# A change to a kernel

A Trainium2 kernel in Tile for eight cores. Each change is traced through the code before it is run; then its result is given, and at the end why.

## The inputs

From the reference program:

~~~python
D_MODEL = 1024
BATCH = 1
SEQ = 2048
DEPTH = 1
EXPAND = 2
D_MIX = EXPAND * D_MODEL
D_CONV = D_MIX // 2
D_LRU = D_MIX - D_CONV
N_CONV_HEADS = 8
N_LRU_HEADS = 16
LRU_HEAD_DIM = D_LRU // N_LRU_HEADS
SHORT_CONV_WIDTH = 3
LRU_CONV_WIDTH = 4
RG_LRU_C = 8.0
RMS_EPS = 1e-6
IN_COLS = 4 * D_CONV + 2 * D_LRU
kernel_name = "hymba_shortconv_rglru_hybrid"
_drawn_inputs = setup_float32
def setup_float32(seed: int = 0) -> dict:
    key = jax.random.key(0)
    ks = jax.random.split(key, 16)
    f32 = jnp.float32
    x = jax.random.normal(ks[0], (BATCH, SEQ, D_MODEL), f32)
    ln_g = 1.0 + 0.02 * jax.random.normal(ks[1], (D_MODEL,), f32)
    w_in = jax.random.normal(ks[2], (D_MODEL, IN_COLS), f32) * D_MODEL ** -0.5
    conv_w = jax.random.normal(ks[3], (SHORT_CONV_WIDTH, D_CONV), f32) * SHORT_CONV_WIDTH ** -0.5
    lru_conv_w = jax.random.normal(ks[4], (LRU_CONV_WIDTH, D_LRU), f32) * LRU_CONV_WIDTH ** -0.5
    lru_conv_b = 0.02 * jax.random.normal(ks[5], (D_LRU,), f32)
    w_a = jax.random.normal(ks[6], (N_LRU_HEADS, LRU_HEAD_DIM, LRU_HEAD_DIM), f32) * LRU_HEAD_DIM ** -0.5
    b_a = 0.02 * jax.random.normal(ks[7], (D_LRU,), f32)
    w_i = jax.random.normal(ks[8], (N_LRU_HEADS, LRU_HEAD_DIM, LRU_HEAD_DIM), f32) * LRU_HEAD_DIM ** -0.5
    b_i = 0.02 * jax.random.normal(ks[9], (D_LRU,), f32)
    a_init = jax.random.uniform(ks[10], (D_LRU,), f32, minval=0.9, maxval=0.999)
    lam = jnp.log(a_init) - jnp.log1p(-a_init)
    conv_out_g = 1.0 + 0.02 * jax.random.normal(ks[11], (D_CONV,), f32)
    lru_out_g = 1.0 + 0.02 * jax.random.normal(ks[12], (D_LRU,), f32)
    w_out = jax.random.normal(ks[13], (D_MIX, D_MODEL), f32) * D_MIX ** -0.5
    final_g = 1.0 + 0.02 * jax.random.normal(ks[14], (D_MODEL,), f32)
    return {"x": x, "ln_g": ln_g, "w_in": w_in, "conv_w": conv_w,
            "lru_conv_w": lru_conv_w, "lru_conv_b": lru_conv_b,
            "w_a": w_a, "b_a": b_a, "w_i": w_i, "b_i": b_i, "lam": lam,
            "conv_out_g": conv_out_g, "lru_out_g": lru_out_g,
            "w_out": w_out, "final_g": final_g}
def setup_float32(seed=0):
    import zlib
    import numpy as np
    out = dict(_drawn_inputs(seed))
    spreads = {}
    factors = {'ln_g': 2.87,
     'b_a': 8.0,
     'b_i': 8.0,
     'conv_out_g': 32.34,
     'lru_out_g': 32.691,
     'final_g': 8.26,
     'lru_conv_b': 3.058}
    for name, (base, spread) in spreads.items():
        noise = np.random.default_rng([zlib.crc32(name.encode()), seed]).standard_normal(out[name].shape)
        drawn = base * np.exp(spread * noise) if base else spread * noise
        out[name] = __import__('jax').numpy.asarray(drawn.astype(out[name].dtype))
    for name, factor in factors.items():
        out[name] = (out[name] * factor).astype(out[name].dtype)
    return out
def setup_inputs():
    return {k: jnp.asarray(v).astype(jnp.bfloat16) for k, v in setup_float32(0).items()}
~~~

## The kernel

This version passes the check below.

~~~python
from contextlib import ExitStack
import ml_dtypes
import numpy as np
import concourse.bass as bass
from concourse import mybir
from concourse.libnrt import PhysicalAddress, get_dma_mask_from_physical, logical_to_physical_core_id
ACT = mybir.ActivationFunctionType
ALU = mybir.AluOpType
AX = mybir.AxisListType
BF = mybir.dt.bfloat16
F32 = mybir.dt.float32
NLE = "natural_log_exp_and_others"
SILU = "silu_and_others"
ALL8 = [list(range(8))]
def input_shard_spec():
    return {"x": (None, ("core_a", "core_b", "hbm"), None)}
def constants():
    ca = np.zeros((128, 384), np.float32)
    ca[:, :128] = np.eye(128)
    ca[:, 128:256] = 1.0 / 128
    for h in range(2):
        ca[h * 64:h * 64 + 64, 256 + h * 64:320 + h * 64] = 1.0 / 64
    ct = np.zeros((8, 32), np.float32)
    for r in range(8):
        for i in range(8):
            ct[r, i] = 1.0 if (0 < i < r) else 0.0
            ct[r, 8 + i] = 0.0 if (i < r or i == 0) else 1.0
            ct[r, 16 + i] = 1.0 if i < r else 0.0
            ct[r, 24 + i] = 1.0 if i == r - 1 else 0.0
    return ca.astype(ml_dtypes.bfloat16), ct
def kernel(tc, ins, outs):
    nc = tc.nc
    pe, dve, act, pl, sp = nc.tensor, nc.vector, nc.scalar, nc.gpsimd, nc.sync
    ca, ct = constants()
    ca_d = nc.inline_tensor(ca, name="const_a")
    ct_d = nc.inline_tensor(ct, name="const_t")
    x2 = ins["x"].rearrange("b s d -> (b s) d")
    out2 = outs[0].rearrange("b s d -> (b s) d")
    w_in, w_out = ins["w_in"], ins["w_out"]
    with ExitStack() as st:
        E = mybir.EngineType
        st.enter_context(tc.manual_schedule(engines={E.PE, E.Activation, E.Pool, E.SP}))
        P = st.enter_context(tc.sbuf_pool(name="P", bufs=1))
        R = st.enter_context(tc.sbuf_pool(name="R", bufs=2))
        PS = st.enter_context(tc.psum_pool(name="PS", bufs=6))
        PG = st.enter_context(tc.psum_pool(name="PG", bufs=2))
        def T(name, shape, dt=BF, tag=None):
            return P.tile(shape, dt, name=name, tag=tag or name)
        def psum(name, dt=F32, n=512):
            return PS.tile([128, n], dt, name=name, tag="ps")
        def psg(name):
            return PG.tile([128, 512], F32, name=name, tag="pg")
        xt = [T(f"x{i}", [128, 1024]) for i in range(2)]
        cat = T("cat", [128, 384])
        lgr = T("lgr", [8, 128])
        rows = T("rows", [104, 128])
        sp.dma_start(out=xt[0][:], in_=x2[0:128, :])
        act.dma_start(out=xt[1][:], in_=x2[128:256, :])
        sp.dma_start(out=cat[:], in_=ca_d[:, :])
        act.dma_start(out=lgr[:], in_=ins["ln_g"].rearrange("(j p) -> j p", p=128))
        off = {}
        r0 = 0
        for nm, n in (("lam", 8), ("lru_conv_w", 32), ("lru_conv_b", 8), ("b_a", 8), ("b_i", 8), ("conv_w", 24),
                      ("conv_out_g", 8), ("lru_out_g", 8)):
            src = ins[nm]
            src = src.rearrange("k (j p) -> (k j) p", p=128) if len(src.shape) == 2 else src.rearrange("(j p) -> j p", p=128)
            pl.dma_start(out=rows[r0:r0 + n, :], in_=src)
            off[nm] = r0
            r0 += n
        wgc = T("wgc", [128, 4, 8, 256], tag="big0")
        wxl = T("wxl", [128, 4, 8, 256], tag="big1")
        wgl = T("wgl", [128, 4, 8, 256])
        wc1 = T("wc1", [128, 2, 8, 512])
        wcv = [[T(f"wc{q}{i}", [128, 8, 512]) for i in range(2)] if q != 1 else [wc1[:, 0], wc1[:, 1]] for q in range(3)]
        loads = []
        def after(ins, other):
            tc.add_manual_dep(ins.ins, other.ins.name,
                              mybir.DependencyInfo(mybir.DependencyClass.Sync, mybir.DependencyReason.DATA))
        def big_load(out, in_):
            ins = sp.dma_start(out=out, in_=in_)
            if len(loads) >= 3:
                after(ins, loads[-3])
            loads.append(ins)
        def wload(t, col, n):
            big_load(t, w_in[:, col:col + n].rearrange("(k p) c -> p k c", p=128))
        for p in range(4):
            wload(wgc[:, p], 3072 + 256 * p, 256)
        pid = sp.partition_id()
        tab = T("tab", [128, 32], F32)
        wload(wxl[:, 0], 4096, 256)
        sp.dma_start(out=tab[:], in_=ct_d[bass.ds(pid, 1), :].squeeze(0).partition_broadcast(128))
        wag = T("wag", [128, 8, 128])
        wig = T("wig", [128, 8, 128])
        zz = T("zz", [128, 512], tag="m1")
        dve.memset(zz[:], 0.0)
        dve.memset(wag[:].bitcast(mybir.dt.uint32), 0)
        dve.memset(wig[:].bitcast(mybir.dt.uint32), 0)
        for s in range(2):
            for w, t in (("w_a", wag), ("w_i", wig)):
                sp.dma_start(out=t[s * 64:(s + 1) * 64, :, s * 64:(s + 1) * 64],
                             in_=ins[w].rearrange("(j s) d e -> s d j e", s=2)[s])
        for p in range(1, 4):
            wload(wxl[:, p], 4096 + 256 * p, 256)
        fg = T("fg", [128, 1024])
        for i in range(2):
            for q, col in ((1, 1024), (2, 2048), (0, 0)):
                for c in range(2):
                    wload(wcv[q][i][:, :, 256 * c:256 * c + 256], col + 512 * i + 256 * c, 256)
        for p in range(4):
            wload(wgl[:, p], 5120 + 256 * p, 256)
        woa = T("woa", [128, 2, 4, 1024], tag="big0")
        wo = [woa[:, 0], woa[:, 1]] + [T(f"wo{i}", [128, 4, 1024])[:] for i in (2, 3)]
        def wo_load(i):
            for c in range(2):
                r = i * 512 + c * 256
                big_load(wo[i][:, 2 * c:2 * c + 2, :], w_out[r:r + 256, :].rearrange("(k p) d -> p k d", p=128))
        wo_load(0)
        wo_load(1)
        ident = cat[:, 0:128]
        act.preload_act_table_set(NLE)
        epst = T("epst", [128, 2], F32)
        dve.memset(epst[:, 0:1], 1e-6)
        dve.memset(epst[:, 1:2], 1e-18)
        warm = psg("warm")
        xT = T("xT", [128, 8, 260])
        ss = T("ss", [128, 8], F32)
        scr = T("scr", [128, 1024])
        xn = [T(f"xnn{i}", [128, 1024], tag=f"xn{i}") for i in range(2)]
        lng = T("lng", [128, 8], F32)
        def ln_stats(i):
            act.activation(scr[:, 0:512], xt[i][:, 0:512], ACT.Square, scale=1.0 / 32, accum_out=ss[:, 4 * i:4 * i + 1])
            dve.scalar_tensor_tensor(scr[:, 512:1024], xt[i][:, 512:1024], 1.0 / 1024, xt[i][:, 512:1024],
                                     ALU.mult, ALU.mult, accum_out=ss[:, 4 * i + 1:4 * i + 2])
            dve.tensor_scalar(ss[:, 4 * i + 1:4 * i + 2], ss[:, 4 * i + 1:4 * i + 2], 1e-6, None, ALU.add)
            act.activation(ss[:, 4 * i + 2:4 * i + 3], ss[:, 4 * i:4 * i + 1], ACT.Ln, bias=ss[:, 4 * i + 1:4 * i + 2])
            act.activation(ss[:, 4 * i + 3:4 * i + 4], ss[:, 4 * i + 2:4 * i + 3], ACT.Exp, scale=-0.5)
        tps = {}
        def ln_transpose(i):
            dve.tensor_scalar(xn[i][:], xt[i][:], ss[:, 4 * i + 3:4 * i + 4], None, ALU.mult)
            tp = tps[i] = PS.tile([128, 8, 128], BF, name="tp", tag="ps")
            for k in range(8):
                pe.transpose(tp[:, k, :], xn[i][:, k * 128:(k + 1) * 128], ident)
        def ln_evac(i):
            lo = 4 + i * 128
            tp = tps[i]
            for k0, k1 in ((0, 3), (3, 5)):
                dve.tensor_tensor(xT[:, k0:k1, lo:lo + 128], tp[:, k0:k1],
                                  lng[:, k0:k1].unsqueeze(2).to_broadcast([128, k1 - k0, 128]), ALU.mult)
            for k in (5, 6, 7):
                act.activation(xT[:, k, lo:lo + 128], tp[:, k, :], ACT.Copy, scale=lng[:, k:k + 1])
        def warm_up(n):
            for _ in range(n):
                pe.matmul(warm[:], lhsT=zz[:, 0:128], rhs=zz[:], start=True, stop=True)
        warm_up(9)
        ln_stats(0)
        pl0 = psg("pl0")
        pl0b = pl0[:].bitcast(BF)
        pe.transpose(pl0b[:, 0:8], lgr[:], ident[0:8, 0:8])
        dve.tensor_copy(lng[:], pl0b[:, 0:8])
        ln_stats(1)
        ln_transpose(0)
        warm_up(4)
        ln_transpose(1)
        warm_up(2)
        ln_evac(0)
        ln_evac(1)
        hx = T("hx", [128, 8, 4])
        dve.tensor_copy(hx[:], xT[:, :, 256:260])
        evh = T("evh", [128, 8, 32])
        with tc.collective(replica_groups=ALL8, shared_outs=[evh[:]], sems=1) as cc:
            inc = cc.remote_dma_broadcast_einops(evh[:], hx[:].rearrange("p k f -> p (k f)"), remote_sem=cc.sems[0],
                                                 repeat="R p f -> S p R f")
            cc.wait_inc(cc.sems[0], inc, acquire=[evh[:]])
        sgc = T("sgc", [128, 8, 256])
        gps = {}
        def g_mm(w, p, lo, n):
            for t in range(2):
                for k in range(8):
                    pe.matmul(gps[p][:, t * 256 + lo:t * 256 + lo + n], lhsT=w[:, p, k, t * 128:(t + 1) * 128],
                              rhs=xT[:, k, 4 + lo:4 + lo + n], start=(k == 0), stop=(k == 7))
        def g_silu(p, sg):
            act.activation(sg[:, 2 * p:2 * p + 2, :], gps[p][:].rearrange("p (t s) -> p t s", t=2), ACT.Silu)
        for p in range(2):
            gps[p] = psum("gps")
            g_mm(wgc, p, 0, 128)
        for p in range(2):
            g_mm(wgc, p, 128, 128)
        pp = psg("pp")
        ppb = pp[:].bitcast(BF)
        pe.transpose(ppb[:, 0:104], rows[:], ident[0:104, 0:104])
        prm = T("prm", [128, 104], F32)
        dve.tensor_copy(prm[:], ppb[:, 0:104])
        def pcol(nm, idx):
            return prm[:, off[nm] + idx:off[nm] + idx + 1]
        lam = prm[:, off["lam"]:off["lam"] + 8]
        ls = T("ls", [128, 8, 8], F32)
        L = lambda i: ls[:, i, :]
        s4 = T("s4", [128, 8], F32)
        hba = T("hba", [128, 16], F32)
        dve.tensor_scalar(L(7), lam, -1.0, None, ALU.mult)
        dve.tensor_tensor(L(0), lam, L(7), ALU.max)
        act.activation(L(1), L(0), ACT.Exp, scale=-1.0)
        dve.tensor_scalar(L(2), L(1), 1.0, None, ALU.add)
        act.activation(L(3), L(2), ACT.Ln)
        act.preload_act_table_set(SILU)
        dve.tensor_scalar(L(4), L(2), -1.0, None, ALU.add)
        dve.tensor_tensor(L(4), L(1), L(4), ALU.subtract)
        dve.reciprocal(L(5), L(2))
        dve.tensor_tensor(L(4), L(4), L(5), ALU.mult)
        dve.tensor_scalar(L(7), L(7), 0.0, None, ALU.max)
        dve.tensor_tensor(L(4), L(4), L(7), ALU.add)
        dve.tensor_tensor(L(3), L(3), L(4), ALU.add)
        dve.tensor_scalar(s4[:], L(3), -4.0, None, ALU.mult)
        dve.tensor_scalar(hba[:], prm[:, off["b_a"]:off["b_a"] + 16], 0.5, None, ALU.mult)
        for p in range(2):
            g_silu(p, sgc)
        for p in range(2, 4):
            gps[p] = psum("gps")
            g_mm(wgc, p, 0, 256)
            g_silu(p, sgc)
        for j in range(8):
            pl.tensor_scalar(sgc[:, j, :], sgc[:, j, :], pcol("conv_out_g", j), 0.0, ALU.mult, ALU.add)
        htmp = T("htmp", [128, 32, 8])
        dve.tensor_tensor(htmp[:], evh[:].rearrange("p r f -> p f r"),
                          tab[:, 24:32].unsqueeze(1).to_broadcast([128, 32, 8]), ALU.mult)
        with nc.allow_low_precision("one nonzero term"):
            dve.tensor_reduce(xT[:, :, 0:4], htmp[:].rearrange("p (k f) r -> p k f r", f=4), AX.X, ALU.add)
        la = T("la", [128, 8, 256], F32)
        t2 = T("t2", [128, 8, 256], F32)
        iu = T("iu", [128, 8, 256])
        rsum = T("rsum", [128, 8], F32)
        pxs, ubs = {}, {}
        def pe_x(j):
            pxs[j] = psum("px")
            for k in range(8):
                pe.matmul(pxs[j][:, 0:260], lhsT=wxl[:, j // 2, k, (j % 2) * 128:(j % 2 + 1) * 128], rhs=xT[:, k, :],
                          start=(k == 0), stop=(k == 7))
        def u_taps(j):
            px = pxs[j]
            u32 = R.tile([128, 256], F32, name="u32", bufs=3)
            act.activation(u32[:], px[:, 1:257], ACT.Identity, scale=pcol("lru_conv_w", j), bias=pcol("lru_conv_b", j))
            for k in (1, 2):
                dve.scalar_tensor_tensor(u32[:], px[:, 1 + k:257 + k], pcol("lru_conv_w", k * 8 + j), u32[:], ALU.mult, ALU.add)
            ubs[j] = R.tile([128, 256], BF, name="ub", bufs=3)
            dve.scalar_tensor_tensor(ubs[j][:], px[:, 4:260], pcol("lru_conv_w", 24 + j), u32[:], ALU.mult, ALU.add)
        def gates(j):
            pg = psg("pg")
            pe.matmul(pg[:, 0:256], lhsT=wag[:, j, :], rhs=ubs[j][:], start=True, stop=True)
            pe.matmul(pg[:, 256:512], lhsT=wig[:, j, :], rhs=ubs[j][:], start=True, stop=True)
            rt = R.tile([128, 256], F32, name="rt")
            act.activation(rt[:], pg[:, 0:256], ACT.Tanh, scale=0.5, bias=hba[:, j:j + 1], accum_out=rsum[:, j:j + 1])
            it = R.tile([128, 256], BF, name="it")
            act.activation(it[:], pg[:, 256:512], ACT.Tanh, scale=0.5, bias=hba[:, 8 + j:9 + j])
            pl.tensor_scalar(la[:, j, :], rt[:], s4[:, j:j + 1], s4[:, j:j + 1], ALU.mult, ALU.add)
            if j % 2 == 0:
                i1 = R.tile([128, 256], F32, name="i1", bufs=1)
                pl.tensor_scalar(i1[:], it[:], 1.0, 1.0, ALU.mult, ALU.add)
                pl.tensor_tensor(iu[:, j, :], i1[:], ubs[j][:], ALU.mult)
            else:
                dve.scalar_tensor_tensor(iu[:, j, :], it[:], 1.0, ubs[j][:], ALU.add, ALU.mult)
        cs = T("cs", [128, 8, 260])
        y_t = T("y_t", [128, 8, 256])
        sqc = T("sqc", [128, 8, 256], tag="sq")
        cvs, cxs, cxp = {}, {}, {}
        def proj(q, h, out, lo, n):
            for k in range(8):
                pe.matmul(out, lhsT=wcv[q][h // 4][:, k, (h % 4) * 128:(h % 4 + 1) * 128], rhs=xT[:, k, lo:lo + n],
                          start=(k == 0), stop=(k == 7))
        pcs = {}
        def pe_c(h):
            pcs[h] = psum("pc")
            proj(1, h, pcs[h][:, 0:260], 0, 260)
        def conv_c(h):
            pe_c(h)
            act.copy(cs[:, h, :], pcs[h][:, 0:260])
        def conv_x(h):
            px = psum("pxc")
            proj(2, h, px[:, 0:260], 0, 260)
            cxs[h] = R.tile([128, 260], BF, name="cx", bufs=4)
            cxp[h] = px
        def conv_cx(h):
            px = cxp[h]
            dve.tensor_tensor(cxs[h][:], cs[:, h, :], px[:, 0:260], ALU.mult)
        def taps(h, on_pool):
            if h % 2 == 0:
                cvs[h // 2] = R.tile([128, 2, 256], F32, name="cv", bufs=2)
            cv = cvs[h // 2][:, h % 2, :]
            cx = cxs[h]
            w = [pcol("conv_w", 8 * k + h) for k in range(3)]
            if on_pool:
                tmp = R.tile([128, 256], F32, name="ctmp", bufs=1)
                pl.tensor_scalar(cv, cx[:, 2:258], w[0], 0.0, ALU.mult, ALU.add)
                for k in (1, 2):
                    pl.tensor_scalar(tmp[:], cx[:, 2 + k:258 + k], w[k], 0.0, ALU.mult, ALU.add)
                    pl.tensor_tensor(cv, cv, tmp[:], ALU.add)
            else:
                act.activation(cv, cx[:, 2:258], ACT.Copy, scale=w[0])
                for k in (1, 2):
                    dve.scalar_tensor_tensor(cv, cx[:, 2 + k:258 + k], w[k], cv, ALU.mult, ALU.add)
        def conv_b(i):
            pb = psum("pb")
            for t in range(2):
                proj(0, 2 * i + t, pb[:, t * 256:(t + 1) * 256], 4, 256)
            return pb
        def conv_y(i, pb):
            s = slice(2 * i, 2 * i + 2)
            dve.tensor_tensor(y_t[:, s, :], cvs[i][:], pb[:].rearrange("p (t s) -> p t s", t=2), ALU.mult)
        def conv_sq(i):
            s = slice(2 * i, 2 * i + 2)
            act.activation(sqc[:, s, :], y_t[:, s, :], ACT.Square)
        pe_x(0)
        pe_x(1)
        u_taps(0)
        for j in range(8):
            if j < 6:
                pe_x(j + 2)
            if j < 7:
                u_taps(j + 1)
            if j % 2 == 1 and j < 7:
                conv_c(j // 2)
            if j == 6:
                conv_x(0)
                conv_c(3)
            if j == 7:
                conv_x(1)
                conv_x(2)
            gates(j)
            if j == 4:
                act.activation(t2[:, 0:4, :], la[:, 0:4, :], ACT.Tanh, scale=-1.0)
        st.enter_context(tc.manual_schedule(engines={E.DVE}))
        act.activation(t2[:, 4:8, :], la[:, 4:8, :], ACT.Tanh, scale=-1.0)
        carry = T("carry", [128, 16], F32)
        at = T("at", [128, 8], F32)
        m1 = {}
        mu = {}
        G = [slice(0, 4), slice(4, 8)]
        act.preload_act_table_set(NLE)
        def decay_a(g):
            act.activation(la[:, G[g], :], la[:, G[g], :], ACT.Exp)
        def decay_l(g):
            m1[g] = T("m1", [128, 4, 256], F32, tag=("m1", "sq")[g])
            act.activation(m1[g][:], t2[:, G[g], :], ACT.Ln, scale=0.5, bias=epst[:, 1:2])
            act.activation(t2[:, G[g], :], t2[:, G[g], :], ACT.Ln, bias=1.0)
        def decay_s(g):
            dve.tensor_tensor(m1[g][:], m1[g][:], t2[:, G[g], :], ALU.subtract)
        def decay_m(g):
            mu[g] = T("mu", [128, 4, 256], tag=("scr", "mu1")[g])
            act.activation(mu[g][:], m1[g][:], ACT.Exp, scale=0.5)
        def drive(g):
            dve.tensor_tensor(iu[:, G[g], :], mu[g][:], iu[:, G[g], :], ALU.mult)
        def scan1(j):
            dve.tensor_tensor_scan(t2[:, j, :], la[:, j, :], iu[:, j, :], 0.0, ALU.mult, ALU.add)
        def X(*hs):
            for h in hs:
                conv_x(h)
        def C(*hs):
            for h in hs:
                conv_c(h)
        def norm(i, sq, mat, z):
            sl = slice(2 * i, 2 * i + 2)
            ps = psg("pn")
            pe.matmul(ps[:], lhsT=mat, rhs=sq[:, sl, :].rearrange("p t s -> p (t s)"), start=True, stop=True)
            l1 = R.tile([128, 512], F32, name="l1", bufs=1)
            act.activation(l1[:], ps[:], ACT.Ln, bias=epst[:, 0:1])
            r1 = R.tile([128, 512], BF, name="r1", bufs=4)
            act.activation(r1[:], l1[:], ACT.Exp, scale=-0.5)
            return lambda: dve.tensor_tensor(z[:, sl, :], z[:, sl, :], r1[:].rearrange("p (t s) -> p t s", t=2), ALU.mult)
        def conv_norm(i):
            return norm(i, sqc, cat[:, 128:256], sgc)
        def gate_y(eng, i):
            sl = slice(2 * i, 2 * i + 2)
            eng.tensor_tensor(sgc[:, sl, :], sgc[:, sl, :], y_t[:, sl, :], ALU.mult)
        decay_l(0)
        conv_cx(0)
        taps(0, True)
        conv_cx(1)
        taps(1, True)
        dve.scalar_tensor_tensor(at[:], rsum[:], 256.0, s4[:], ALU.add, ALU.mult)
        conv_cx(2)
        taps(2, True)
        for h in (4, 5):
            pe_c(h)
            dve.tensor_copy(cs[:, h, :], pcs[h][:, 0:260])
        X(3)
        conv_cx(3)
        taps(3, True)
        decay_s(0)
        decay_a(0)
        decay_m(0)
        decay_l(1)
        decay_a(1)
        pb0 = conv_b(0)
        X(4, 5)
        conv_cx(4)
        taps(4, True)
        conv_cx(5)
        conv_y(0, pb0)
        drive(0)
        C(6, 7)
        scan1(0)
        scan1(1)
        scan1(2)
        decay_s(1)
        decay_m(1)
        act.activation(carry[:, 0:8], at[:], ACT.Exp)
        scan1(3)
        drive(1)
        for j in range(4, 8):
            scan1(j)
        carry_done = dve.tensor_copy(carry[:, 8:16], t2[:, :, 255:256].rearrange("p j o -> p (j o)"))
        every = T("every", [128, 8, 16], F32)
        with tc.collective(replica_groups=ALL8, shared_outs=[every[:]], sems=1) as cc:
            taps(5, True)
            inc = cc.remote_dma_broadcast_einops(every[:], carry[:], remote_sem=cc.sems[0], repeat="R p f -> S p R f")
            cc.wait_inc(cc.sems[0], inc, acquire=[every[:]])
        gate_y(pl, 0)
        del loads[:]
        loads += [carry_done] * 3
        wo_load(2)
        wo_load(3)
        sp.dma_start(out=fg[:], in_=ins["final_g"][:].partition_broadcast(128))
        conv_sq(0)
        pb1 = conv_b(1)
        X(6, 7)
        conv_y(1, pb1)
        conv_sq(1)
        conv_cx(6)
        conv_cx(7)
        gate_y(pl, 1)
        taps(6, False)
        taps(7, False)
        pb2 = conv_b(2)
        z0 = conv_norm(0)
        pb3 = conv_b(3)
        z1 = conv_norm(1)
        conv_y(3, pb3)
        conv_sq(3)
        gate_y(dve, 3)
        conv_y(2, pb2)
        conv_sq(2)
        gate_y(dve, 2)
        for k in range(8):
            w = wo[2 + k // 4][:, k % 4, :]
            pl.tensor_scalar(w, w, pcol("lru_out_g", k), 0.0, ALU.mult, ALU.add)
        z0()
        z1()
        cA = T("cA", [128, 8, 8], F32)
        cH = T("cH", [128, 8, 8], F32)
        cS = T("cS", [128, 8, 8], F32)
        ev = every[:].rearrange("p r (w j) -> p w j r", w=2)
        def tb(c):
            return tab[:, c:c + 8].unsqueeze(1).to_broadcast([128, 8, 8])
        def fl(t):
            return t[:].rearrange("p j r -> p (j r)")
        def combine():
            dve.tensor_tensor(cA[:], ev[:, 0], tb(0), ALU.mult)
            dve.tensor_tensor(cA[:], cA[:], tb(8), ALU.add)
            dve.tensor_tensor(cH[:], ev[:, 1], tb(16), ALU.mult)
            dve.tensor_tensor_scan(fl(cS), fl(cA), fl(cH), 0.0, ALU.mult, ALU.add)
        hb = T("hb", [128, 8, 256], tag="cs")
        def scan2(j):
            dve.tensor_tensor_scan(hb[:, j, :], la[:, j, :], iu[:, j, :], cS[:, j, 7:8], ALU.mult, ALU.add)
        combine()
        sgl = T("sgl", [128, 8, 256])
        zc, zl = sgc, sgl
        sql = T("sql", [128, 8, 256], tag="m1")
        gps[0] = psum("gps")
        g_mm(wgl, 0, 0, 256)
        gps[1] = psum("gps")
        g_mm(wgl, 1, 0, 256)
        z3 = conv_norm(3)
        gps[2] = psum("gps")
        g_mm(wgl, 2, 0, 256)
        z2 = conv_norm(2)
        act.preload_act_table_set(SILU)
        gps[3] = psum("gps")
        g_mm(wgl, 3, 0, 256)
        def sq_h(i):
            sl = slice(2 * i, 2 * i + 2)
            act.activation(sql[:, sl, :], hb[:, sl, :], ACT.Square)
        def gate_h(i):
            sl = slice(2 * i, 2 * i + 2)
            dve.tensor_tensor(sgl[:, sl, :], sgl[:, sl, :], hb[:, sl, :], ALU.mult)
        scan2(0)
        scan2(1)
        z3()
        z2()
        for j in range(2, 8):
            scan2(j)
        g_silu(0, sgl)
        g_silu(1, sgl)
        sq_h(0)
        g_silu(2, sgl)
        sq_h(1)
        g_silu(3, sgl)
        act.preload_act_table_set(NLE)
        sq_h(2)
        sq_h(3)
        for i in range(4):
            gate_h(i)
        scr = T("scr2", [128, 1024], tag="scr")
        ot = [T(f"ot{i}", [128, 1024], tag=f"xn{i}") for i in range(2)]
        fs = T("fs", [128, 8], F32)
        po = {}
        def po_first(i, d):
            po[i, d] = psum("po")
            if i == 1:
                pe.matmul(po[i, d][:], lhsT=ident, rhs=xt[i][:, d * 512:(d + 1) * 512], start=True, stop=False)
        def po_mm(i, d, z, half, ks):
            for k in ks:
                pe.matmul(po[i, d][:], lhsT=z[:, k, i * 128:(i + 1) * 128],
                          rhs=wo[half * 2 + k // 4][:, k % 4, d * 512:(d + 1) * 512],
                          start=(i == 0 and half == 0 and k == 0), stop=(half == 1 and k == 7))
        hres = T("hres", [128, 2, 512], F32, tag="sq")
        def fin_sq(i, d):
            sl = slice(d * 512, (d + 1) * 512)
            h = po[i, d][:]
            if i == 0:
                dve.tensor_tensor(hres[:, d, :], po[i, d][:], xt[i][:, sl], ALU.add)
                h = hres[:, d, :]
            act.activation(scr[:, sl], h, ACT.Square, scale=1.0 / 32, accum_out=fs[:, 4 * i + d:4 * i + d + 1])
            return h
        def fin_out(i, hs):
            b = 4 * i
            act.activation(fs[:, b + 2:b + 3], fs[:, b + 1:b + 2], ACT.Ln, bias=fs[:, b:b + 1])
            act.activation(fs[:, b + 3:b + 4], fs[:, b + 2:b + 3], ACT.Exp, scale=-0.5)
            act.activation(scr[:, 0:512], hs[0], ACT.Copy, scale=fs[:, b + 3:b + 4])
            dve.scalar_tensor_tensor(ot[i][:, 512:1024], hs[1], fs[:, b + 3:b + 4], fg[:, 512:1024], ALU.mult, ALU.mult)
            dve.tensor_tensor(ot[i][:, 0:512], scr[:, 0:512], fg[:, 0:512], ALU.mult)
        def half0(i, d):
            po_first(i, d)
            po_mm(i, d, zc, 0, range(8))
        def last(i):
            hs = []
            for d in range(2):
                po_mm(i, d, zl, 1, range(8))
                hs.append(fin_sq(i, d))
                if d == 0:
                    dve.tensor_scalar(fs[:, 4 * i:4 * i + 1], fs[:, 4 * i:4 * i + 1], 1e-6, None, ALU.add)
            fin_out(i, hs)
        def lru_norm(i):
            return norm(i, sql, cat[:, 256:384], sgl)
        def lru_norm(i):
            return norm(i, sql, cat[:, 256:384], sgl)
        half0(0, 0)
        lru_norm(0)()
        lru_norm(1)()
        half0(0, 1)
        lru_norm(2)()
        half0(1, 0)
        lru_norm(3)()
        last(0)
        half0(1, 1)
        last(1)
        fin = [T(f"fin{i}", [128, 8, 1024], tag=("big1", "wc1")[i]) for i in range(2)]
        groups = [(0, (1, 4)), (0, (2, 5)), (0, (6, 3, 7))] + [(1, (r,)) for r in (1, 4, 2, 5, 6, 3, 7)]
        def sem_of(i, r):
            return [n for n, (gi, rs) in enumerate(groups) if gi == i and r in rs][0]
        with tc.collective(replica_groups=ALL8, shared_outs=[fin[0][:], fin[1][:]], sems=len(groups)) as cc:
            for arm in tc.SwitchCoreId([mybir.EngineType.Pool], n=128):
                rank = arm.logical % 8
                root = logical_to_physical_core_id(arm.logical - rank, arm.node_id_4, trn_type="TRN2")
                mask = get_dma_mask_from_physical(arm.pa.phys, root)
                dst = PhysicalAddress.from_phys(root, node_id=arm.node_id_4)
                for i in range(2):
                    if rank != 0:
                        cc.remote_dma(fin[i][:, rank, :], ot[i][:], remote_sem=cc.sems[sem_of(i, rank)], pid=dst.pnc,
                                      routing_id=dst.rid, dma_engine_mask=mask)
                if rank == 0:
                    cc.wait_entry_barrier(synchronizes=[fin[0][:], fin[1][:]])
                    for i, rs in groups:
                        cc.wait_inc(cc.sems[sem_of(i, rs[0])], sum(16 if r < 4 else 8 for r in rs),
                                    acquire=[fin[i][:, r, :] for r in rs])
        o4 = out2.rearrange("(r i p) d -> i p r d", r=8, i=2)
        with tc.If(pid == 0):
            for n, (i, rs) in enumerate(groups):
                if n in (0, 3):
                    sp.dma_start(out=o4[i][:, 0], in_=ot[i][:])
                for r in rs:
                    sp.dma_start(out=o4[i][:, r], in_=fin[i][:, r, :])
~~~

## The check

Each version is built for the chip and then run in the instruction-level simulator with its race detector on. The run must end, and the outputs must be finite and agree with the reference within bounds. A version can fail by a data race, a semaphore race, a deadlock, NaN or inf, wrong values, a read of memory that it has not written, or a refusal by the build. The simulator fills memory that was never written with NaN and refuses most reads of bytes that still belong to an earlier tile. Tile gives a tile its slot at its first write; tiles of one tag take their slots in the order in which the code first writes them, while other ready work may be reordered; a deadlock over slots is found when the kernel is built.

## Change 1, to the kernel above

~~~diff
--- before.py
+++ after.py
@@ -101,13 +101,13 @@
                              in_=ins[w].rearrange("(j s) d e -> s d j e", s=2)[s])
         for p in range(1, 4):
             wload(wxl[:, p], 4096 + 256 * p, 256)
+            wload(wgl[:, p - 1], 5120 + 256 * (p - 1), 256)
+        wload(wgl[:, 3], 5120 + 256 * 3, 256)
         fg = T("fg", [128, 1024])
         for i in range(2):
             for q, col in ((1, 1024), (2, 2048), (0, 0)):
                 for c in range(2):
                     wload(wcv[q][i][:, :, 256 * c:256 * c + 256], col + 512 * i + 256 * c, 256)
-        for p in range(4):
-            wload(wgl[:, p], 5120 + 256 * p, 256)
         woa = T("woa", [128, 2, 4, 1024], tag="big0")
         wo = [woa[:, 0], woa[:, 1]] + [T(f"wo{i}", [128, 4, 1024])[:] for i in (2, 3)]
         def wo_load(i):
@@ -308,27 +308,38 @@
         def conv_sq(i):
             s = slice(2 * i, 2 * i + 2)
             act.activation(sqc[:, s, :], y_t[:, s, :], ACT.Square)
+        sgl = T("sgl", [128, 8, 256])
+        def g_unit(n):
+            p, t = divmod(n, 2)
+            if t == 0:
+                gps[p] = psum("gpl")
+            for k in range(8):
+                pe.matmul(gps[p][:, t * 256:t * 256 + 256], lhsT=wgl[:, p, k, t * 128:(t + 1) * 128],
+                          rhs=xT[:, k, 4:260], start=(k == 0), stop=(k == 7))
+            if t == 1:
+                g_silu(p, sgl)
+                for j in (2 * p, 2 * p + 1):
+                    pl.tensor_scalar(sgl[:, j, :], sgl[:, j, :], pcol("lru_out_g", j), 0.0, ALU.mult, ALU.add)
         pe_x(0)
         pe_x(1)
         u_taps(0)
+        units = {1: (0,), 2: (1,), 3: (2,), 4: (3,), 5: (4,), 6: (5, 6), 7: (7,)}
         for j in range(8):
             if j < 6:
                 pe_x(j + 2)
             if j < 7:
                 u_taps(j + 1)
-            if j % 2 == 1 and j < 7:
-                conv_c(j // 2)
-            if j == 6:
-                conv_x(0)
-                conv_c(3)
+            for n in units.get(j, ()):
+                g_unit(n)
             if j == 7:
-                conv_x(1)
-                conv_x(2)
+                pe_c(0)
             gates(j)
             if j == 4:
                 act.activation(t2[:, 0:4, :], la[:, 0:4, :], ACT.Tanh, scale=-1.0)
+            if j == 6:
+                act.activation(t2[:, 4:6, :], la[:, 4:6, :], ACT.Tanh, scale=-1.0)
         st.enter_context(tc.manual_schedule(engines={E.DVE}))
-        act.activation(t2[:, 4:8, :], la[:, 4:8, :], ACT.Tanh, scale=-1.0)
+        act.activation(t2[:, 6:8, :], la[:, 6:8, :], ACT.Tanh, scale=-1.0)
         carry = T("carry", [128, 16], F32)
         at = T("at", [128, 8], F32)
         m1 = {}
@@ -370,80 +381,83 @@
         def gate_y(eng, i):
             sl = slice(2 * i, 2 * i + 2)
             eng.tensor_tensor(sgc[:, sl, :], sgc[:, sl, :], y_t[:, sl, :], ALU.mult)
+        def CX(h):
+            if h:
+                pe_c(h)
+            conv_x(h)
+        def cs_copy(eng, h):
+            (eng.tensor_copy if eng is dve else eng.copy)(cs[:, h, :], pcs[h][:, 0:260])
         decay_l(0)
+        dve.scalar_tensor_tensor(at[:], rsum[:], 256.0, s4[:], ALU.add, ALU.mult)
+        CX(0)
+        cs_copy(dve, 0)
         conv_cx(0)
         taps(0, True)
+        CX(1)
+        cs_copy(dve, 1)
         conv_cx(1)
         taps(1, True)
-        dve.scalar_tensor_tensor(at[:], rsum[:], 256.0, s4[:], ALU.add, ALU.mult)
+        decay_l(1)
+        decay_s(0)
+        CX(2)
+        cs_copy(dve, 2)
         conv_cx(2)
         taps(2, True)
-        for h in (4, 5):
-            pe_c(h)
-            dve.tensor_copy(cs[:, h, :], pcs[h][:, 0:260])
-        X(3)
+        decay_s(1)
+        decay_m(0)
+        decay_a(0)
+        drive(0)
+        decay_m(1)
+        CX(3)
+        cs_copy(dve, 3)
         conv_cx(3)
         taps(3, True)
-        decay_s(0)
-        decay_a(0)
-        decay_m(0)
-        decay_l(1)
-        decay_a(1)
-        pb0 = conv_b(0)
-        X(4, 5)
-        conv_cx(4)
-        taps(4, True)
-        conv_cx(5)
-        conv_y(0, pb0)
-        drive(0)
-        C(6, 7)
         scan1(0)
         scan1(1)
+        decay_a(1)
+        act.activation(carry[:, 0:8], at[:], ACT.Exp)
         scan1(2)
-        decay_s(1)
-        decay_m(1)
-        act.activation(carry[:, 0:8], at[:], ACT.Exp)
         scan1(3)
         drive(1)
-        for j in range(4, 8):
-            scan1(j)
+        CX(4)
+        cs_copy(act, 4)
+        conv_cx(4)
+        scan1(4)
+        scan1(5)
+        CX(5)
+        cs_copy(act, 5)
+        scan1(6)
+        scan1(7)
         carry_done = dve.tensor_copy(carry[:, 8:16], t2[:, :, 255:256].rearrange("p j o -> p (j o)"))
+        conv_cx(5)
         every = T("every", [128, 8, 16], F32)
         with tc.collective(replica_groups=ALL8, shared_outs=[every[:]], sems=1) as cc:
-            taps(5, True)
+            taps(4, True)
             inc = cc.remote_dma_broadcast_einops(every[:], carry[:], remote_sem=cc.sems[0], repeat="R p f -> S p R f")
             cc.wait_inc(cc.sems[0], inc, acquire=[every[:]])
-        gate_y(pl, 0)
         del loads[:]
         loads += [carry_done] * 3
         wo_load(2)
         wo_load(3)
         sp.dma_start(out=fg[:], in_=ins["final_g"][:].partition_broadcast(128))
+        pb0 = conv_b(0)
+        CX(6)
+        cs_copy(act, 6)
+        taps(5, False)
+        conv_y(0, pb0)
+        gate_y(pl, 0)
         conv_sq(0)
+        CX(7)
+        cs_copy(act, 7)
+        conv_cx(6)
+        taps(6, False)
+        conv_cx(7)
         pb1 = conv_b(1)
-        X(6, 7)
+        taps(7, False)
         conv_y(1, pb1)
+        gate_y(pl, 1)
         conv_sq(1)
-        conv_cx(6)
-        conv_cx(7)
-        gate_y(pl, 1)
-        taps(6, False)
-        taps(7, False)
-        pb2 = conv_b(2)
         z0 = conv_norm(0)
-        pb3 = conv_b(3)
-        z1 = conv_norm(1)
-        conv_y(3, pb3)
-        conv_sq(3)
-        gate_y(dve, 3)
-        conv_y(2, pb2)
-        conv_sq(2)
-        gate_y(dve, 2)
-        for k in range(8):
-            w = wo[2 + k // 4][:, k % 4, :]
-            pl.tensor_scalar(w, w, pcol("lru_out_g", k), 0.0, ALU.mult, ALU.add)
-        z0()
-        z1()
         cA = T("cA", [128, 8, 8], F32)
         cH = T("cH", [128, 8, 8], F32)
         cS = T("cS", [128, 8, 8], F32)
@@ -458,46 +472,37 @@
             dve.tensor_tensor(cH[:], ev[:, 1], tb(16), ALU.mult)
             dve.tensor_tensor_scan(fl(cS), fl(cA), fl(cH), 0.0, ALU.mult, ALU.add)
         hb = T("hb", [128, 8, 256], tag="cs")
+        zc, zl = sgc, sgl
+        sql = T("sql", [128, 8, 256], tag="m1")
         def scan2(j):
             dve.tensor_tensor_scan(hb[:, j, :], la[:, j, :], iu[:, j, :], cS[:, j, 7:8], ALU.mult, ALU.add)
-        combine()
-        sgl = T("sgl", [128, 8, 256])
-        zc, zl = sgc, sgl
-        sql = T("sql", [128, 8, 256], tag="m1")
-        gps[0] = psum("gps")
-        g_mm(wgl, 0, 0, 256)
-        gps[1] = psum("gps")
-        g_mm(wgl, 1, 0, 256)
-        z3 = conv_norm(3)
-        gps[2] = psum("gps")
-        g_mm(wgl, 2, 0, 256)
-        z2 = conv_norm(2)
-        act.preload_act_table_set(SILU)
-        gps[3] = psum("gps")
-        g_mm(wgl, 3, 0, 256)
         def sq_h(i):
             sl = slice(2 * i, 2 * i + 2)
             act.activation(sql[:, sl, :], hb[:, sl, :], ACT.Square)
-        def gate_h(i):
+        def gate_h(eng, i):
             sl = slice(2 * i, 2 * i + 2)
-            dve.tensor_tensor(sgl[:, sl, :], sgl[:, sl, :], hb[:, sl, :], ALU.mult)
+            eng.tensor_tensor(sgl[:, sl, :], sgl[:, sl, :], hb[:, sl, :], ALU.mult)
+        combine()
+        pb2 = conv_b(2)
+        z1 = conv_norm(1)
+        z0()
         scan2(0)
         scan2(1)
-        z3()
-        z2()
-        for j in range(2, 8):
-            scan2(j)
-        g_silu(0, sgl)
-        g_silu(1, sgl)
         sq_h(0)
-        g_silu(2, sgl)
+        gate_h(pl, 0)
+        conv_y(2, pb2)
+        conv_sq(2)
+        gate_y(pl, 2)
+        pb3 = conv_b(3)
+        z2 = conv_norm(2)
+        z1()
+        scan2(2)
+        scan2(3)
         sq_h(1)
-        g_silu(3, sgl)
-        act.preload_act_table_set(NLE)
-        sq_h(2)
-        sq_h(3)
-        for i in range(4):
-            gate_h(i)
+        gate_h(pl, 1)
+        conv_y(3, pb3)
+        conv_sq(3)
+        gate_y(dve, 3)
         scr = T("scr2", [128, 1024], tag="scr")
         ot = [T(f"ot{i}", [128, 1024], tag=f"xn{i}") for i in range(2)]
         fs = T("fs", [128, 8], F32)
@@ -527,9 +532,6 @@
             act.activation(scr[:, 0:512], hs[0], ACT.Copy, scale=fs[:, b + 3:b + 4])
             dve.scalar_tensor_tensor(ot[i][:, 512:1024], hs[1], fs[:, b + 3:b + 4], fg[:, 512:1024], ALU.mult, ALU.mult)
             dve.tensor_tensor(ot[i][:, 0:512], scr[:, 0:512], fg[:, 0:512], ALU.mult)
-        def half0(i, d):
-            po_first(i, d)
-            po_mm(i, d, zc, 0, range(8))
         def last(i):
             hs = []
             for d in range(2):
@@ -542,18 +544,38 @@
             return norm(i, sql, cat[:, 256:384], sgl)
         def lru_norm(i):
             return norm(i, sql, cat[:, 256:384], sgl)
-        half0(0, 0)
-        lru_norm(0)()
+        po_first(0, 0)
+        po_mm(0, 0, zc, 0, range(4))
+        z2()
+        scan2(4)
+        scan2(5)
+        gate_h(dve, 2)
+        sq_h(2)
+        po_mm(0, 0, zc, 0, range(4, 6))
+        z3 = conv_norm(3)
+        po_first(0, 1)
+        po_mm(0, 1, zc, 0, range(6))
+        l0 = lru_norm(0)
+        z3()
+        scan2(6)
+        scan2(7)
+        gate_h(dve, 3)
+        sq_h(3)
+        l0()
+        for d in range(2):
+            po_mm(0, d, zc, 0, (6, 7))
         lru_norm(1)()
-        half0(0, 1)
+        po_first(1, 0)
+        po_mm(1, 0, zc, 0, range(4))
         lru_norm(2)()
-        half0(1, 0)
+        po_mm(1, 0, zc, 0, range(4, 8))
         lru_norm(3)()
         last(0)
-        half0(1, 1)
+        po_first(1, 1)
+        po_mm(1, 1, zc, 0, range(8))
         last(1)
         fin = [T(f"fin{i}", [128, 8, 1024], tag=("big1", "wc1")[i]) for i in range(2)]
-        groups = [(0, (1, 4)), (0, (2, 5)), (0, (6, 3, 7))] + [(1, (r,)) for r in (1, 4, 2, 5, 6, 3, 7)]
+        groups = [(i, (r,)) for i in range(2) for r in (1, 3, 5, 4, 7, 2, 6)]
         def sem_of(i, r):
             return [n for n, (gi, rs) in enumerate(groups) if gi == i and r in rs][0]
         with tc.collective(replica_groups=ALL8, shared_outs=[fin[0][:], fin[1][:]], sems=len(groups)) as cc:
@@ -574,7 +596,7 @@
         o4 = out2.rearrange("(r i p) d -> i p r d", r=8, i=2)
         with tc.If(pid == 0):
             for n, (i, rs) in enumerate(groups):
-                if n in (0, 3):
+                if n in (0, 7):
                     sp.dma_start(out=o4[i][:, 0], in_=ot[i][:])
                 for r in rs:
                     sp.dma_start(out=o4[i][:, r], in_=fin[i][:, r, :])
~~~

### Trace

1. Hunks, in order.
- Loads: the `wgl` loads move ahead of the `wcv` loads. Tile and column ranges are unchanged.
- Before the gate loop: `sgl` is created early. A new `g_unit` writes `ps` banks, `sgl`, and a Pool scale by `lru_out_g`.
- Gate loop: conv work leaves, `units` and `pe_c(0)` enter, and the second `t2` tanh is split 4:6 and 6:8.
- Middle section: `CX` and `cs_copy` are added. Decay, drive, scan1, taps, conv_b, conv_y and gate_y are reordered. Tags touched: `cs`, `cx`, `cv`, `ctmp`, `ps`, `m1`, `sq`, `scr`, `mu1`.
- The scaling of `wo[2..3]` by `lru_out_g` is removed.
- scan2, norms and gate_h are interleaved (`hb`, `sql`, `r1`, `pg`).
- Final projection: `half0` is split into partial K ranges.
- `groups` becomes 14 single-rank entries, and the test becomes `n in (0, 7)`.

2. Loads. The loop gives p=1: wxl 1 and wgl 0; p=2: wxl 2 and wgl 1; p=3: wxl 3 and wgl 2; then wgl 3. Columns are 5120 + 256·(0..3), as before. The first reader is `g_unit(0)` at j=1, which follows every one of these writes. The tile has its own tag. Closed.

3. Is the `lru_out_g` factor lost or doubled? `g_unit` multiplies `sgl[:, j, :]` by `pcol("lru_out_g", j)` for j = 2p, 2p+1 after `g_silu(p, sgl)`, and the `wo` loop is gone, so it is applied once. K index k in the second half of `w_out` matches channel block j. `prm` columns 96..103 hold the parameter, written before the loop. Pool operands are all SBUF, so GpSimd's lack of PSUM access is respected. Closed.

4. `g_unit` in PSUM. n=0 takes a `ps` bank and writes columns 0:256; n=1 writes 256:512 and then Silu reads both. The `start=True` of t=1 clears the bits of the whole bank, but the t=0 group has already stopped; the Trainium skill's page on PSUM says that clearing touches bits, not data. Closed by `t == 1` running after all eight k of t=0.

5. `ps` slots through the loop (six). First writes go px0, px1, px2, px3, gpl0, px4, px5, gpl1, px6, px7, gpl2, gpl3, pc0. At j=1, px4 is not yet written and the live set is px2, px3, gpl0. At j=6, units (5, 6): gpl2 gets its Silu in unit 5, then gpl3 opens with px7 still being read. At j=7, pc0 joins gpl3. There are never six live with a reader stuck behind. Closed.

6. `t2` ranges. At j=6 after `gates(6)`, `la[:, 4:6]` is complete from gates(4) and gates(5). After the loop, 6:8 follows gates(7). All eight columns are covered. Silu and Tanh both run before `act.preload_act_table_set(NLE)`. Closed.

7. Shared SBUF tags. `sq`: m1[1], then sqc, then hres; `decay_m(1)` is written before `conv_sq(0)`, and `conv_norm(3)` before `last(0)`. `m1`: zz, m1[0], sql; `decay_m(0)` precedes `sq_h(0)`. `cs`: hb's first write `scan2(0)` follows `conv_cx(7)` on the Vector engine. No wait there points at later work on its own queue.

8. The `cv` tag. The tile is made by `cvs[h // 2] = R.tile([128, 2, 256], F32, name="cv", bufs=2)`: one tile per pair of heads, two slots. Accessors by pair:
- cvs[0]: taps(0), taps(1), last reader `conv_y(0, pb0)`.
- cvs[1]: taps(2), taps(3), last reader `conv_y(1, pb1)`.
- cvs[2]: taps(4), taps(5), last reader `conv_y(2, pb2)`.
The first write of cvs[2] therefore needs `conv_y(0, pb0)` or `conv_y(1, pb1)` to have finished. Question: where do those stand relative to the first writes of cvs[2]?

9. New order after scan1(7): `conv_cx(5)`; in the collective block `taps(4, True)`; loads; `pb0 = conv_b(0)`; `CX(6)`; `cs_copy(act, 6)`; `taps(5, False)`; `conv_y(0, pb0)`. By engine:
- Pool: taps(0), taps(1) fill cvs[0]; taps(2), taps(3) fill cvs[1]; then `pl.tensor_scalar(cv, cx[:, 2:258], w[0], ...)` of taps(4) is the first write of cvs[2]. Both slots are held.
- ACT: `act.activation(cv, cx[:, 2:258], ACT.Copy, scale=w[0])` of taps(5) writes the second half of that same cvs[2], because 5 // 2 = 2 and 5 % 2 = 1. It has no address until cvs[2] has a slot.
- Vector: `dve.scalar_tensor_tensor(cv, ..., cv, ...)` for k = 1, 2 of taps(5) reads and writes that half, so it waits for the ACT write. Only after these two comes `conv_y(0, pb0)`.

10. May the Vector engine move `conv_y(0)` ahead of taps(5)? `st.enter_context(tc.manual_schedule(engines={E.DVE}))` stands before this region and is held by the ExitStack, so Vector instructions here keep the written order; Pool, ACT and PE were already manual. The cycle is then: cvs[2]'s slot waits for the release of cvs[0]; that waits for `conv_y(0)`; that is queued behind the two taps(5) Vector instructions; those need cvs[2]'s slot. Does cvs[1] offer a way out? Its reader `conv_y(1, pb1)` is later still, after taps(6) and taps(7). No other slot exists with `bufs=2`.

11. Did the earlier order have the same cycle? There taps(4) and taps(5) were both `True`, all on Pool, and the Vector queue ran conv_cx(4), conv_cx(5), conv_y(0) with no dependence on cvs[2]. Pool merely waited for conv_y(0). Making taps(5) `False` and putting it ahead of conv_y(0) places cvs[2] accesses on the Vector queue in front of the release. The fault is new.

12. Remaining places, briefly. `cx` has four slots: cx4 needs taps(0) and cx5 needs taps(1), both earlier and independent. The next `cv` pair repeats the pattern: taps(6, False) and taps(7, False) write cvs[3] before `conv_y(1, pb1)`, but with cvs[0] freed by conv_y(0) a slot could go to cvs[2] only, so cvs[3] would need conv_y(1) and a second cycle exists. `conv_cx(4)` reads the `cs` copy by ACT and a PSUM operand alone, legal for one PSUM input.

13. The final projection: po(0,0) takes k 0..3, 4..5, 6..7 and po(0,1) takes 0..5, 6..7, each with `start` only at k=0 in its own bank; `zc` pairs come after z0, z1, z2, z3. Groups: seven per i, so n=7 is the first of i=1, and sums are 16 or 8 per rank as in the expression. No fault seen.

14. Weighing: the cycle over the two `cv` slots rests on fixed order for Vector and on the tag's slots going in the order of first writes, and so holds on every schedule; slots are resolved while the kernel is built, ahead of any simulated value. A deadlock at build is forecast, with cvs[2] waiting for `conv_y(0, pb0)` and `conv_y(0, pb0)` standing behind taps(5).

Verdict before the run: it deadlocks (chance of passing: 3 in 100).

### Result

The version deadlocked.

~~~text
concourse.bass_interp.DeadlockException: Deadlock detected!
Tile cv_872 (needed by I-874, InstTensorScalarPtr from kernel.py::292) is waiting for a slot of tag 'cv' (without tag= or offset=, a tile's tag is its name) of pool 'R' (bufs=2); all of that tag's slots are held by cv_715, cv_774.
If the tiles on a line above must be live at the same time, raise bufs= for their tag or give some of them another tag.
Core 0, ins I-875, InstTensorScalarPtr from kernel.py::294 deadlocked waiting for instruction I-874, InstTensorScalarPtr from kernel.py::292 to start in instruction I-875
Core 0, ins I-876, InstTensorTensor from kernel.py::295 deadlocked waiting for instruction I-874, InstTensorScalarPtr from kernel.py::292 to complete in instruction I-876
Core 0, ins I-876, InstTensorTensor from kernel.py::295 deadlocked waiting for instruction I-875, InstTensorScalarPtr from kernel.py::294 to complete in instruction I-876
Core 0, ins I-877, InstTensorScalarPtr from kernel.py::294 deadlocked waiting for instruction I-875, InstTensorScalarPtr from kernel.py::294 to complete in instruction I-877
Core 0, ins I-877, InstTensorScalarPtr from kernel.py::294 deadlocked waiting for instruction I-876, InstTensorTensor from kernel.py::295 to complete in instruction I-877
Core 0, ins I-878, InstTensorTensor from kernel.py::295 deadlocked waiting for instruction I-876, InstTensorTensor from kernel.py::295 to complete in instruction I-878
Core 0, ins I-878, InstTensorTensor from kernel.py::295 deadlocked waiting for instruction I-877, InstTensorScalarPtr from kernel.py::294 to complete in instruction I-878
Core 0, ins I-879, InstRemoteDMABroadcastHostgenTriggerAnt from kernel.py::436 deadlocked waiting for instruction I-878, InstTensorTensor from kernel.py::295 to start in instruction I-879
Core 0, ins I-880, InstRemoteWaitInc from kernel.py::437 deadlocked waiting for instruction I-879, InstRemoteDMABroadcastHostgenTriggerAnt from kernel.py::436 to complete in instruction I-880
[cut]
~~~

## Trying a fix

Step 10 found it: cv_872, needed by I-874 at line 292, is cvs[2]; cv_715 and cv_774 are cvs[0] and cvs[1]. The cut report omits the Vector side. Step 12 names the twin at cvs[3]. Each release must precede the next pair's Vector taps, which costs no SBUF.

~~~diff
--- before.py
+++ after.py
@@ -444,6 +444,6 @@
         CX(6)
         cs_copy(act, 6)
+        conv_y(0, pb0)
         taps(5, False)
-        conv_y(0, pb0)
         gate_y(pl, 0)
         conv_sq(0)
@@ -451,9 +451,9 @@
         cs_copy(act, 7)
         conv_cx(6)
+        pb1 = conv_b(1)
+        conv_y(1, pb1)
         taps(6, False)
         conv_cx(7)
-        pb1 = conv_b(1)
         taps(7, False)
-        conv_y(1, pb1)
         gate_y(pl, 1)
         conv_sq(1)
~~~

`conv_y(0, pb0)` now needs only taps 0 and 1 and `conv_b(0)`, so cvs[2] gets a slot; `conv_y(1, pb1)` likewise frees one for cvs[3] before taps(6). PE keeps its order, and at most four of the six `ps` banks are live. Buffer sizes stay the same. What remains is a fault the deadlock hid, in the late norms or the 14 semaphores; recounting their slots shows none, so a pass is likely. Chance of passing: 88 in 100.

The patched version passed the check.

The passing run confirms the two moves together; neither was tested alone, and the patched version was not run on a chip. They cure the fault. "must precede" holds while `bufs=2` stays, and "the next pair" is the pair that takes the freed slot: cvs[2] after cvs[0], cvs[3] after cvs[1]. "at most four of the six" is false: `pb0`, pc6, pxc6, pc7, pxc7 and `pb1` can hold all six. The patch gives up the written order with `taps(6, False)` ahead of `conv_b(1)`, which could not have run with two slots, since cvs[3] waits for `conv_y(1, pb1)` and that reads `pb1`.

## Why change 1 failed

A tile takes its slot at its first write, and a slot comes free only after the last use of its holder. On a queue of fixed order, nothing ahead of the last use that is to free the slot may need the waiting tile. The rule comes from the message and the code. Before the change, `taps(5, True)` ran on Pool and `conv_y(1, pb1)` preceded `taps(6, False)`, so Vector met no tap of a waiting tile ahead of the release.

On a chip. The build stops while the instructions are being ordered, so no program exists and nothing reaches a chip.

The trace in hindsight. The forecast was right. Steps 8 to 10 decided it, and they hold. The result settles the slot question: the message names the tag, both holders and the Pool write that waits.

Step 12's second cycle, `taps(6, False)` and `taps(7, False)` ahead of `conv_y(1, pb1)`, follows from the code but no run reached it. The patched version does not have it, since `conv_y(1, pb1)` is now written before `taps(6, False)`. Its pass also supports the closings of steps 5, 7 and 13, in the simulator.

To carry over. When a change moves work onto an in-order queue or reorders work on it, list each rotating tag's tiles with their last readers. Check that no instruction ahead of a last reader on that queue needs, directly or through another queue, the tile waiting for the slot which that reader releases.
